# A change to a kernel

A Trainium2 kernel in raw Bass. Each change is traced through the code before it is run; then its result is given, and at the end why.

## The inputs

From the reference program:

~~~python
D_MODEL = 1024
BATCH = 1
SEQ = 512
DEPTH = 2
DEC_BATCH = 8
DEC_SEQ = 8
PAST_LEN = 2048
PAGE_SIZE = 128
N_MIXERS = 2
N_MLSTM = (DEPTH + 1) // 2
N_SWA = DEPTH // 2
MLSTM_HEADS = 4
MLSTM_DV = D_MODEL // MLSTM_HEADS
MLSTM_DK = MLSTM_DV // 2
MLSTM_CHUNK = 64
SWA_HEAD_DIM = 64
SWA_HEADS = D_MODEL // SWA_HEAD_DIM
SWA_KV_HEADS = 4
SWA_GROUP = SWA_HEADS // SWA_KV_HEADS
WINDOW = 128
ROT_DIM = SWA_HEAD_DIM // 4
ROPE_THETA = 500000.0
D_FF = 2816
CONV_W = 3
EPS = 1e-6
kernel_name = 'hybrid_mlstm_swa_convglu_step'
_drawn_inputs = setup_inputs
def setup_inputs(seed: int = 0) -> dict:
    key = jax.random.key(seed)
    ks = jax.random.split(key, 24)
    f32 = jnp.float32
    nrm = lambda k, shape, s: jax.random.normal(k, shape, f32) * s
    w_buf = min(WINDOW, PAST_LEN)
    mlstm_in_width = 2 * MLSTM_HEADS * MLSTM_DK + 2 * MLSTM_HEADS * MLSTM_DV + 2 * MLSTM_HEADS
    swa_in_width = (SWA_HEADS + 2 * SWA_KV_HEADS) * SWA_HEAD_DIM
    b_gates = jnp.concatenate([
        nrm(ks[0], (N_MLSTM, MLSTM_HEADS), 0.1),
        3.0 + nrm(ks[1], (N_MLSTM, MLSTM_HEADS), 0.1)], axis=-1)
    return {
        'x_prompt': nrm(ks[2], (BATCH, SEQ, D_MODEL), 1.0),
        'x_sample': nrm(ks[3], (DEC_BATCH, DEC_SEQ, D_MODEL), 1.0),
        'state_mlstm_C': nrm(ks[4], (N_MLSTM, DEC_BATCH, MLSTM_HEADS, MLSTM_DK, MLSTM_DV), 0.1),
        'state_mlstm_n': nrm(ks[5], (N_MLSTM, DEC_BATCH, MLSTM_HEADS, MLSTM_DK), 0.5),
        'state_mlstm_m': nrm(ks[6], (N_MLSTM, DEC_BATCH, MLSTM_HEADS), 1.0),
        'cache_swa_k': nrm(ks[7], (N_SWA, DEC_BATCH, w_buf, SWA_KV_HEADS, SWA_HEAD_DIM), 1.0),
        'cache_swa_v': nrm(ks[8], (N_SWA, DEC_BATCH, w_buf, SWA_KV_HEADS, SWA_HEAD_DIM), 1.0),
        'state_ffn_conv': nrm(ks[9], (DEPTH, DEC_BATCH, CONV_W - 1, D_FF), 1.0),
        'norm_mix': 1.0 + nrm(ks[10], (DEPTH, D_MODEL), 0.02),
        'norm_ffn': 1.0 + nrm(ks[11], (DEPTH, D_MODEL), 0.02),
        'w_mlstm_in': nrm(ks[12], (N_MLSTM, D_MODEL, mlstm_in_width), D_MODEL ** -0.5),
        'b_mlstm_gates': b_gates,
        'mlstm_head_norm': 1.0 + nrm(ks[13], (N_MLSTM, MLSTM_HEADS * MLSTM_DV), 0.02),
        'w_mlstm_out': nrm(ks[14], (N_MLSTM, MLSTM_HEADS * MLSTM_DV, D_MODEL), (MLSTM_HEADS * MLSTM_DV) ** -0.5),
        'w_swa_qkv': nrm(ks[15], (N_SWA, D_MODEL, swa_in_width), D_MODEL ** -0.5),
        'swa_q_norm': 1.0 + nrm(ks[16], (N_SWA, SWA_HEAD_DIM), 0.02),
        'swa_k_norm': 1.0 + nrm(ks[17], (N_SWA, SWA_HEAD_DIM), 0.02),
        'swa_sinks': nrm(ks[18], (N_SWA, SWA_HEADS), 0.5),
        'w_swa_out': nrm(ks[19], (N_SWA, SWA_HEADS * SWA_HEAD_DIM, D_MODEL), (SWA_HEADS * SWA_HEAD_DIM) ** -0.5),
        'w_ffn_up': nrm(ks[20], (DEPTH, D_MODEL, 2 * D_FF), D_MODEL ** -0.5),
        'ffn_conv_w': nrm(ks[21], (DEPTH, CONV_W, D_FF), CONV_W ** -0.5),
        'ffn_conv_b': nrm(ks[22], (DEPTH, D_FF), 0.02),
        'w_ffn_down': nrm(ks[23], (DEPTH, D_FF, D_MODEL), D_FF ** -0.5),
    }
def setup_inputs(seed=0):
    import zlib
    import numpy as np
    out = dict(_drawn_inputs(seed))
    spreads = {}
    factors = {'mlstm_head_norm': 4.544,
     'swa_q_norm': 8.0,
     'swa_k_norm': 2.834,
     'swa_sinks': 64.0,
     'ffn_conv_b': 4.068}
    for name, (base, spread) in spreads.items():
        noise = np.random.default_rng([zlib.crc32(name.encode()), seed]).standard_normal(out[name].shape)
        drawn = base * np.exp(spread * noise) if base else spread * noise
        out[name] = __import__('jax').numpy.asarray(drawn.astype(out[name].dtype))
    for name, factor in factors.items():
        out[name] = (out[name] * factor).astype(out[name].dtype)
    return out
~~~

## The kernel

This version passes the check below. Parts that the changes do not touch are left out, as marked.

~~~python
import concourse.bass as bass
from concourse import mybir
from contextlib import ExitStack
D = 1024
SEQ = 512
NB, TB = 8, 8
NS = NB * TB
T = SEQ + NS
HALF = T // 2
KD = D // 128
FF = 2816
KF = FF // 128
# ... lines 13 to 49 left out
def build(nc, I, O):
# ... lines 51 to 53 left out
    with ctx:
# ... lines 55 to 107 left out
        GM = sb("GM", [4, T], into=early)
# ... lines 109 to 117 left out
        Cst = sb("Cst", [128, 2, 4, DV + 1], into=ph)
# ... lines 119 to 204 left out
        hsem = {s: sem("head_" + s) for s in ("r", "d", "s", "ss", "es", "ws", "nraw", "nq", "q", "e", "w", "kwm", "u", "c", "num", "cs", "csi",
                                              "sq", "z", "f", "t", "g", "hi", "lo", "sat", "pad", "nin", "so")}
# ... lines 207 to 622 left out
        def _(pe):
# ... lines 624 to 784 left out
                nc.tensor.matmul(PS[:, 1, 0:RW], sel, R16[:, T:T + RW], start=True, stop=True).then_inc(hsem["r"], 1)
                nc.tensor.matmul(PS[:, 0, :], sel, R16[:, 0:SEQ], start=True, stop=False)
                nc.tensor.matmul(PS[:, 0, :].rearrange("p (i t) -> p i t", i=4), ident16[:, :],
                                 cm16[:, :].unsqueeze(1).to_broadcast([128, 4, 128]), start=False,
                                 stop=True).then_inc(hsem["d"], 1)
                for i in range(4):
                    m = nc.tensor.matmul(PS[:, 2, 128 * i:128 * (i + 1)], kT[:, h, 128 * i:128 * (i + 1)],
                                         qT[:, h, 128 * i:128 * (i + 1)], start=True, stop=True)
                m.then_inc(hsem["s"], 1)
            def head_states(h, chunks):
                for i in chunks:
                    if i >= 2:
                        pe.wait_ge(hsem["c"], 4 * h + i - 1)
                    elif h:
                        pe.wait_ge(hsem["f"], h)
                    else:
                        pe.wait_ge(hsem["nraw"], 2)
                    nc.tensor.matmul(PS[:, 4 + i % 2, 0:DV + 1], kw[:, i, 128 * h:128 * (h + 1)], vM[:, i, h, :],
                                     start=True, stop=True).then_inc(hsem["u"], 1)
            def head_old_memories(h):
                hb = h % 2
                pe.wait_ge(hsem["q"], h + 1)
                if h == 0:
                    pe.wait_ge(hsem["ws"], 1)
                pe.wait_ge(dC0[hb], 16 * (h // 2 + 1))
                nc.tensor.matmul(PS[:, 3, 0:DV + 1], wsP[:, h, :], vM[0:NS, 4, h, :], start=True, stop=False,
                                 skip_group_check=True)
                nc.tensor.matmul(PS[:, 3, DV:DV + 1], nqP[:, hb, :], ones[:, 0:1], start=False, stop=False,
                                 skip_group_check=True)
                for s in range(2):
                    for g in range(4):
                        nc.tensor.matmul(PS[32 * g:32 * (g + 1), 3, 0:DV], qsP[:, hb, s, 32 * g:32 * (g + 1)],
                                         C0[:, hb, 4 * s + g, :], start=False, stop=(s == 1), skip_group_check=True)
            def head_values(h):
                hb = h % 2
                pe.wait_ge(hsem["w"], h + 1)
                pe.wait_ge(hsem["c"], 4 * h + 4)
                for i in range(4):
                    out, nq = PS[:, 4 + i // 2, DV * (i % 2):DV * (i % 2 + 1)], PS[:, 3, DV + 1 + i:DV + 2 + i]
                    w = w4[:, hb, 128 * i:128 * (i + 1)]
                    nc.tensor.matmul(out, w, vM[:, i, h, 0:DV], start=True, stop=(i == 0), skip_group_check=True)
                    if i:
                        q = qr[:, hb, 128 * (i - 1):128 * i]
                        nc.tensor.matmul(out, q, Cst[:, hb, i - 1, 0:DV], start=False, stop=True,
                                         skip_group_check=True)
                    m = nc.tensor.matmul(nq, w, ones[:, 0:1], start=True, stop=(i == 0), skip_group_check=True)
                    if i:
                        m = nc.tensor.matmul(nq, q, Cst[:, hb, i - 1, DV:DV + 1], start=False, stop=True,
                                             skip_group_check=True)
                m.then_inc(hsem["num"], 1)
            def head_samples(h, rnd):
                if rnd == 0:
                    pe.wait_ge(free["o"], 2 * h + 2)
                    pe.wait_ge(hsem["kwm"], h + 1)
                else:
                    pe.wait_ge(hsem["csi"], 2 * h + 1)
                for i in range(2):
                    for g in range(2):
                        b = 4 * g + 2 * rnd + i
                        m = nc.tensor.matmul(PS[:, 6 + g, 256 * i:256 * (i + 1)], kwm[32 * g:32 * (g + 1), b, :],
                                             vM[32 * g:32 * (g + 1), 4, h, 0:DV], start=True, stop=True)
                m.then_inc(hsem["cs"], 1)
            def head_turn(h):
                pe.wait_ge(hsem["f"], h + 1)
                if h + 1 < MH:
                    pe.wait_ge(hsem["w"], h + 2)
                    pe.wait_ge(hsem["q"], h + 2)
                long, short = turn_banks(h)
                for e in range(2):
                    for tt in range(4):
                        nc.tensor.transpose(PS[:, long[e], 128 * tt:128 * (tt + 1)],
                                            ftok[:, tt, 128 * e:128 * (e + 1)], ident)
                    m = nc.tensor.transpose(PS[:, short, 128 * e:128 * (e + 1)], ftok[:, 4, 128 * e:128 * (e + 1)], ident)
                m.then_inc(hsem["t"], 1)
            head_scores(0)
            sample_weights()
            for h in range(MH):
                if h:
                    head_scores(h)
                gate_tile(2 * h)
# ... lines 865 to 873 stand in the diff
            def mout_part(u, ks, k_wait=None):
                fm_unit(pe, unit("mout", 0, u), ks, gated, pair(MOUT_PAIR[u]), ks[0] == 0, ks[-1] == KD - 1,
                        k_wait=k_wait, done=(ks[-1] == KD - 1), at=ks[0])
            def gated_ready(k):
                pe.wait_ge(hsem["lo"], k + 1)
            pe.wait_ge(res["mout"][0], 2)
            mout_part(0, range(6), gated_ready)
            pe.wait_ge(hsem["csi"], 2 * MH)
            mout_part(1, range(4))
            pe.wait_ge(hsem["f"], MH)
            nc.tensor.transpose(PS[0:36, 3, 2 * DK:3 * DK], nnew[:, :], ident)
            head_turn(MH - 1)
            def mout_half(hf, ks):
                num, slot, _ = unit("mout", 0, 2)
                pe.wait_ge(lo_ready, num + 1)
                for k in ks:
                    for a, b in THREE:
                        m = nc.tensor.matmul(pair(MOUT_PAIR[2])[:, hf, :], (wH, wL)[a][:, slot, 128 * k:128 * (k + 1)],
                                             gated(b, k)[:, HALF * hf:HALF * (hf + 1)],
                                             start=(k == 0 and (a, b) == THREE[0]),
                                             stop=(k == KD - 1 and (a, b) == THREE[2]))
                return m
            mout_part(1, range(4, 6))
            mout_half(0, range(6))
            mout_part(0, range(6, KD), gated_ready)
            mout_part(1, range(6, KD))
            pe.wait_ge(res["mout"][0], 4)
            mout_half(0, range(6, KD))
            pe.wait_ge(hsem["g"], 2 * MH)
            pe.wait_ge(hsem["nin"], 1)
            mout_half(1, range(KD)).then_inc(unit_used, 1)
            mout_part(3, range(KD))
            for u in range(4):
                pe.wait_ge(res["mout"][0], 4 + u + 1)
                fm_unit(pe, unit("mout", 1, u), range(KD), gated, pair(MOUT_PAIR[u]), True, True)
            pe_ffn(pe, 0)
            def column_sums():
                pe.wait_ge(res["down0"][1], 2 + KD)
                for tt in range(TT):
                    m = nc.tensor.matmul(PS[0:ROWS[tt], 5, tt:tt + 1], sqsum[:, 128 * tt:128 * tt + ROWS[tt]], ones[:, 0:1],
                                         start=True, stop=True)
                m.then_inc(nrm["ps"], 1)
            def group(g):
                kind, args = GROUPS[g]
                pe.wait_ge(asem["trA"], before_group(g))
                if g == 0:
                    pe.wait_ge(dKV, 16 * 7)
                    pe.wait_ge(nrm["rs"], 3)
                if kind == "cache":
                    for q in range(4):
                        J, b = divmod(4 * args + q, NB)
                        m = nc.tensor.transpose(PS[:, group_bank(g), 128 * q:128 * (q + 1)],
                                                Kc[:, b, 128 * J:128 * (J + 1)], ident)
                elif kind == "q":
                    c, tt = args
                    pe.wait_ge(asem["rope"], ROTATED[tt] if c else 2)
                    r = ROWS[tt]
                    for q in range(4):
                        m = nc.tensor.transpose(
                            PS[:, group_bank(g), 128 * q:128 * q + r],
                            qtok[0:r, tt, 512 * c + 128 * q:512 * c + 128 * (q + 1)],
                            ident[0:r, 0:r])
                else:
                    tt = args
                    pe.wait_ge(asem["rope"], 1)
                    r = ROWS[tt]
                    for J in range(2):
                        m = nc.tensor.transpose(PS[:, group_bank(g), 128 * J:128 * J + r],
                                                qtok[0:r, tt, 1024 + 128 * J:1024 + 128 * (J + 1)],
                                                ident[0:r, 0:r])
                m.then_inc(asem["tr"], 1)
            for c in range(3):
                for u in range(4):
                    if c == 2:
                        for g in BEFORE_UNIT[u]:
                            group(g)
                    num, slot, _ = unit("qkv", c, u)
                    pe.wait_ge(lo_ready, num + 1)
                    for tt in range(TT):
                        if u == 0:
# ... lines 954 to 1351 left out
        def _(dve):
# ... lines 1353 to 1438 left out
            chunks = GM[:, 0:SEQ].rearrange("p (i t) -> p i t", t=128)
            nc.vector.tensor_tensor(R[:, T:T + SEQ - 128].rearrange("p (i t) -> p i t", t=128),
                                    chunks[:, 0:3, 127:128].to_broadcast([4, 3, 128]), chunks[:, 1:4, :],
# ... lines 1442 to 1445 left out
            nc.vector.tensor_tensor(WS[:, 0:SEQ].rearrange("p (i t) -> p i t", t=128),
                                    LI[:, 0:SEQ].rearrange("p (i t) -> p i t", t=128),
                                    chunks[:, :, 127:128].to_broadcast([4, 4, 128]), ALU.subtract)
# ... lines 1449 to 1456 left out
                nc.vector.tensor_copy(sel16[32 * part:32 * part + 4, :], const("sel", 4))
            for j in range(4, 8):
                qk_out(j)
            dve.wait_ge(gsem["exps"], 1)
            link("V", dve, nc.vector.tensor_copy(R16[0:4, :], R[:, :]))
            link("V", dve, nc.vector.tensor_tensor(R[:, :], R[:, :], R16[0:4, :], ALU.subtract))
            link("V", dve, nc.vector.tensor_copy(Rm[:, :], R[:, :]))
            nc.vector.tensor_copy(R16[32:36, :], Rm[:, :])
            nc.vector.tensor_tensor(R16[64:68, :], R[:, :], Rm[:, :], ALU.subtract).then_inc(gsem["parts"], 1)
            for c in range(2):
                if c:
                    dve.wait_ge(gsem["tr"], 1)
                    nc.vector.tensor_copy(gcol[:, 0:4, :].rearrange("p a b -> p (a b)"), PS[:, 5, 0:32])
                    nc.vector.tensor_copy(gcol[0:NS, 4, :], PS[0:NS, 5, 32:40])
                    nc.vector.tensor_copy(e1c[:, :, :].rearrange("p a b -> p (a b)"), PS[:, 5, 40:60])
                    nc.vector.tensor_copy(n0T[:, :], PS[:, 5, 64:96]).then_inc(gsem["cols"], 1)
                    dve.wait_ge(gsem["cols"], 1)
                    dve.wait_ge(gsem["m_out"], 32)
                    nc.vector.tensor_copy(cm16[:, :], const("cmask"))
                    nc.vector.tensor_copy(bm16[:, :], const("bmask", NS))
                    for h in range(MH):
                        nc.vector.tensor_scalar(wsm[:, h, :], const("blk", NS), gcol[0:NS, 4, 4 + h:5 + h], None,
                                                ALU.mult)
                    nc.vector.memset(wsP[:, :, :], 0.0)
                    nc.vector.memset(qsP[:, :, :, :], 0.0)
                    nc.vector.memset(nqP[:, :, :], 0.0).then_inc(hsem["pad"], 1)
                for u in range(3):
                    split_dve(dve, ahead(unit("v", c, u)))
                for tt in range(TT):
                    tm_done(dve, "v", c, tt)
                    dst = vM[0:ROWS[tt], tt, 2 * c:2 * c + 2, 0:DV]
                    if tt < TT - 1:
                        m = nc.vector.tensor_scalar(dst, PS[:, tt, :].rearrange("p (h e) -> p h e", h=2),
                                                    xrs[:, tt:tt + 1], 1.0 / WSCALE, ALU.mult, ALU.mult)
                    else:
                        for j, (part, _) in enumerate(tm_parts(tt)):
                            m = nc.vector.tensor_scalar(dst[:, j, :], part, xrs[0:NS, tt:tt + 1], 1.0 / WSCALE,
                                                        ALU.mult, ALU.mult)
                    m.then_inc(free["v"], 1)
                split_dve(dve, ahead(unit("v", c, 3)))
            def spread(a):
                return a.rearrange("p (g s t) -> p s g t", s=4, t=TB)[:, 0:2]
            def by_group(a):
                return a.rearrange("p (s g t) -> p s g t", s=2, t=TB)
            def head_queries(h):
                hb = h % 2
                n0h = n0T[:, :].rearrange("p (s g h) -> p s g h", s=2, h=MH)[:, :, :, h:h + 1]
                dve.wait_ge(hsem["r"], h + 1)
                if h >= 2:
                    dve.wait_ge(hsem["num"], h - 1)
                own = qsP[:, hb, :, :].rearrange("p s (g r t) -> p s g r t", r=4, t=TB)
                for s in range(2):
                    m = nc.vector.tensor_tensor(own[:, s, :, s, :], by_group(qT[:, h, SEQ:T])[:, s],
                                                by_group(PS[:, 1, RW - NS:RW])[:, s], ALU.mult)
                link("V", dve, m)
                nc.vector.tensor_copy(dec[:, hb, 0:3],
                                      PS[:, 1, 0:SEQ - 128].rearrange("p (i t) -> p i t", t=128)[:, :, 127])
                nc.vector.tensor_copy(dec[:, hb, 3:3 + NB], samples(PS[:, 1, RW - NS:RW])[:, :, TB - 1])
                for s in range(2):
                    nc.vector.tensor_tensor(spread(nqP[:, hb, :])[:, s], own[:, s, :, s, :],
                                            n0h[:, s].to_broadcast([128, 4, TB]), ALU.mult)
                nc.vector.tensor_tensor(qr[:, hb, :], qT[:, h, 128:SEQ], PS[:, 1, 0:SEQ - 128],
                                        ALU.mult).then_inc(hsem["q"], 1)
            def head_weights(h):
                hb = h % 2
                dve.wait_ge(hsem["e"], h + 1)
                dve.wait_ge(hsem["s"], h + 1)
                nc.vector.tensor_tensor(w4[:, hb, :], w4[:, hb, :], PS[:, 2, :], ALU.mult).then_inc(hsem["w"], 1)
            def sample_vectors():
                dve.wait_ge(hsem["nraw"], 1)
                nc.vector.tensor_copy(nraw[:, :], PS[:, 4, 0:MH * NB]).then_inc(hsem["nraw"], 1)
            def sample_weights():
                dve.wait_ge(hsem["es"], 1)
                for h in range(MH):
                    m = nc.vector.tensor_tensor(spread(wsP[:, h, :]), by_group(ws64[:, h, :]),
                                                by_group(PS[0:NS, 3, 256 + NS * h:256 + NS * (h + 1)]), ALU.mult)
                m.then_inc(hsem["ws"], 1)
            def head_keys(h):
                if h:
                    dve.wait_ge(hsem["cs"], 2 * h)
# ... lines 1537 to 1548 stand in the diff
                        continue
                    dve.wait_ge(hsem["c"], 4 * h + i)
                    nc.vector.scalar_tensor_tensor(out=Cst[:, hb, i, :], in0=Cst[:, hb, i - 1, :],
                                                   scalar=dec[:, hb, i - 1:i], in1=PS[:, 4 + i % 2, 0:DV + 1],
                                                   op0=ALU.mult, op1=ALU.add).then_inc(hsem["c"], 1)
            def gate_input(t):
                dve.wait_ge(unit_used, SEG0["o"] + t + 1)
                o = so[:, t % 4, :]
                nc.vector.scalar_tensor_tensor(out=halves(o), in0=pair(3), scalar=-1.0 / WSCALE,
                                               in1=halves(rstd[:, :]), op0=ALU.mult, op1=ALU.mult).then_inc(free["o"], 1)
                dve.wait_ge(free["o"], t + 1)
                nc.vector.tensor_scalar(o, o, 88.0, None, ALU.min).then_inc(hsem["sat"], 1)
            def head_normaliser(h):
                dve.wait_ge(hsem["num"], h + 1)
                if h:
                    dve.wait_ge(hsem["f"], h)
                nc.vector.tensor_copy(stat[:, 1, :], PS[:, 3, DV:DV + TT]).then_inc(hsem["nq"], 1)
                dve.wait_ge(hsem["nq"], h + 1)
                link("V", dve, nc.vector.scalar_tensor_tensor(out=stat[:, 1, :], in0=stat[:, 1, :], scalar=EPS,
                                                              in1=stat[:, 1, :], op0=ALU.mult, op1=ALU.mult))
                link("V", dve, nc.vector.scalar_tensor_tensor(out=stat[:, 1, :], in0=e1c[:, :, h], scalar=EPS,
                                                              in1=stat[:, 1, :], op0=ALU.mult, op1=ALU.max))
            def head_stats(h):
                dve.wait_ge(hsem["sq"], h + 1)
                nc.vector.scalar_tensor_tensor(out=stat[:, 2, :], in0=stat[:, 0, :], scalar=1.0 / DV,
                                               in1=stat[:, 1, :], op0=ALU.mult, op1=ALU.add).then_inc(hsem["z"], 1)
            def head_new_memories(h, rnd):
                hb = h % 2
                dve.wait_ge(hsem["cs"], 2 * h + rnd + 1)
                if rnd == 0:
                    n0h = n0T[:, :].rearrange("p (b h) -> p b h", h=MH)[:, :, h]
                    nc.vector.tensor_copy(nnew[:, h:h + 1], Cst[:, hb, 3, DV:DV + 1])
                    link("V", dve, nc.vector.tensor_tensor(nmul[:, :], n0h, dec[:, hb, 3:3 + NB], ALU.mult))
                    nc.vector.tensor_tensor(nnew[:, 4:36].rearrange("p (b h) -> p b h", h=MH)[:, :, h], nmul[:, :],
                                            nraw[:, NB * h:NB * (h + 1)], ALU.add)
                for i in range(2):
                    for g in range(2):
                        b = 4 * g + 2 * rnd + i
                        m = nc.vector.scalar_tensor_tensor(
                            out=C0[:, hb, b, :], in0=C0[:, hb, b, :], scalar=dec[:, hb, 3 + b:4 + b],
                            in1=PS[:, 6 + g, 256 * i:256 * (i + 1)], op0=ALU.mult, op1=ALU.add)
                m.then_inc(hsem["csi"], 1)
            def head_gate(h):
                dve.wait_ge(hsem["t"], h + 1)
                dve.wait_ge(hsem["so"], 2 * h + 2)
                if h:
                    dve.wait_ge(hsem["lo"], 2 * h)
                long, short = turn_banks(h)
                for e in range(2):
                    nw, o = pd[:, 2 * h + e, 4:5], so[:, (2 * h + e) % 4, :]
                    nc.vector.scalar_tensor_tensor(out=hs[:, e, 0:SEQ], in0=PS[:, long[e], :], scalar=nw, in1=o[:, 0:SEQ],
                                                   op0=ALU.mult, op1=ALU.mult)
                    for s in range(2):
                        m = nc.vector.scalar_tensor_tensor(
                            out=by_group(hs[:, e, SEQ:T])[:, s], in0=spread(PS[:, short, 128 * e:128 * (e + 1)])[:, s],
                            scalar=nw, in1=by_group(o[:, SEQ:T])[:, s], op0=ALU.mult, op1=ALU.mult)
                    m.then_inc(hsem["g"], 1)
            def head_low(h):
                for e in range(2):
                    dve.wait_ge(hsem["hi"], 2 * h + e + 1)
                    nc.vector.tensor_tensor(gated(1, 2 * h + e), hs[:, e, :], gated(0, 2 * h + e),
                                            ALU.subtract).then_inc(hsem["lo"], 1)
            dve.wait_ge(gsem["kts"], 1)
            dve.wait_ge(hsem["pad"], 1)
            for h in range(MH):
                head_queries(h)
                if h == 0:
                    sample_vectors()
                head_weights(h)
                if h == 0:
# ... lines 1619 to 1631 stand in the diff
                head_new_memories(h, 1)
                head_stats(h)
            head_gate(MH - 1)
            head_low(MH - 1)
            dve.wait_ge(hsem["lo"], 2 * MH)
            dve_fm_res(dve, "mout", 1, 2, MOUT_PAIR)
            dve_ffn(dve, 0)
            def norm_rope(c):
                nh = 8 if c else 4
                c0 = 512 * QKV[c]
                x = qtok[:, :, c0:c0 + 64 * nh]
                x4 = x.rearrange("p t (h d) -> p t h d", d=HD)
                nc_ = nc.vector
                dve.wait_ge(free["qkv"], TT * (c + 2))
                out = rss[:, :, 0:nh]
                if c:
                    out = out.rearrange("p t (g a) -> p t a g", a=2)
                for tt in range(TT):
                    s = sqx(tt)[0:ROWS[tt], 0:64 * nh]
                    if c:
                        s = s.rearrange("p (a g d) -> p a g d", a=2, d=HD)
                    else:
                        s = s.rearrange("p (h d) -> p h d", d=HD)
                    m = nc_.tensor_reduce(out[0:ROWS[tt], tt], s, AX.X, ALU.add)
                m.then_inc(asem["rss"], 1)
                yield
                dve.wait_ge(asem["rs"], c + 1)
                link("V", dve, nc_.tensor_tensor(x4, x4, rss[:, :, 0:nh].unsqueeze(3).to_broadcast([128, TT, nh, HD]),
                                                 ALU.mult))
                yield
                if c == 0:
                    for tt in range(TT):
                        m = nc_.tensor_tensor(x4[:, tt, :, :], x4[:, tt, :, :],
                                              qw[:, 1, :].unsqueeze(1).to_broadcast([128, nh, HD]), ALU.mult)
                    link("V", dve, m)
                    yield
                lo, hi = x4[:, :, :, 0:8], x4[:, :, :, 8:16]
                turned = [rt[:, q, :, 0:8 * nh].rearrange("p t (h d) -> p t h d", d=8) for q in range(4)]
                for q, (u, name) in enumerate(((lo, "cos"), (hi, "sin"), (hi, "cos"), (lo, "sin"))):
                    table = qturn[:, q] if c else const(name).rearrange("p (t d) -> p t d", d=8)
                    m = nc_.tensor_tensor(turned[q], u, table.unsqueeze(2).to_broadcast([128, TT, nh, 8]), ALU.mult)
                link("V", dve, m)
                nc_.tensor_tensor(lo, turned[0], turned[1], ALU.subtract)
                m = nc_.tensor_tensor(hi, turned[2], turned[3], ALU.add)
                m.then_inc(asem["rope"], 1)
                yield
            def squares_summed(tt):
                src = sqx(tt)[0:ROWS[tt], 0:512].rearrange("p (a g d) -> p a g d", a=2, d=HD)
                return nc.vector.tensor_reduce(rss[0:ROWS[tt], tt, :].rearrange("p (g a) -> p a g", a=2), src,
                                               AX.X, ALU.add)
            def rotate(t0, t1):
                x4 = qtok[:, t0:t1, 512 * QKV[2]:512 * QKV[2] + 512].rearrange("p t (h d) -> p t h d", d=HD)
                if t1 == TT:
                    x = x4[0:NS, 0]
                    link("V", dve, nc.vector.tensor_tensor(x, x, rss[0:NS, 4, :].unsqueeze(2).to_broadcast([NS, 8, HD]),
                                                           ALU.mult))
                lo, hi = x4[:, :, :, 0:8], x4[:, :, :, 8:16]
                turned = [rt[:, q, t0:t1, 0:64].rearrange("p t (h d) -> p t h d", d=8) for q in range(4)]
                for q, u in enumerate((lo, hi, hi, lo)):
                    m = nc.vector.tensor_tensor(turned[q], u, qturn[:, q, t0:t1].unsqueeze(2)
                                                .to_broadcast([128, t1 - t0, 8, 8]), ALU.mult)
                link("V", dve, m)
                nc.vector.tensor_tensor(lo, turned[0], turned[1], ALU.subtract)
                nc.vector.tensor_tensor(hi, turned[2], turned[3], ALU.add).then_inc(asem["rope"], 1)
            dve.wait_ge(asem["cz"], 2)
            dve.wait_ge(dKV, 16 * 7)
            dve.wait_ge(asem["kz"], 16 * TB)
            nc.vector.tensor_scalar(nsinkb[:, :], sinkb[:, :], -1.0, None, ALU.mult)
            nc.vector.tensor_scalar(nsinkr[:, :], sinkr[:, :], -1.0, None, ALU.mult)
            for q, (name, w0) in enumerate((("cos", 0), ("sin", 8), ("cos", 8), ("sin", 0))):
                m = nc.vector.tensor_tensor(qturn[:, q], const(name).rearrange("p (t d) -> p t d", d=8),
                                            qw[:, 0, w0:w0 + 8].unsqueeze(1).to_broadcast([128, TT, 8]), ALU.mult)
            link("V", dve, m)
            steps = iter(())
            for c in range(3):
                next(steps, None)
                if c == 2:
                    for _ in steps:
                        pass
                for u in range(3 if c == 2 else 4):
# ... lines 1712 to 1799 left out
        def _(sp):
# ... lines 1801 to 1814 left out
            def tm(name, w, c0, chunks):
                with sp.Fori(0, chunks) as c:
# ... lines 1817 to 2014 left out
    I = {n: nc.dram_tensor("in_" + n, a.shape, f32, kind="ExternalInput").ap() for n, a in arrays.items()}
# ... lines 2016 to 2019 left out
~~~

## The check

Each version is built for the chip and then run in the instruction-level simulator with its race detector on. The run must end, and the outputs must be finite and agree with the reference within bounds. A version can fail by a data race, a semaphore race, a deadlock, NaN or inf, wrong values, a read of memory that it has not written, or a refusal by the build. The simulator fills memory that was never written with NaN and refuses most reads of bytes that still belong to an earlier tile. The race detector takes semaphore waits and drains, with what follows from them, as order. Queue order serves between TensorE's matmuls and transposes, except in the row-tile case below; on another engine it does not order a compute instruction's write after an earlier compute instruction's read, whatever the distance. It also counts as data races, when nothing orders them, two engines on one PSUM bank and 32-partition quadrant, reads included; two matmuls from different row tiles of one tiling mode into one bank and quadrant; and two Pool instructions in which different Q7 cores both read or both write the same 16 partitions, the cores being counted from each operand's start partition. A wait on an engine's compute instruction covers its earlier compute instructions. Most reads of SBUF or PSUM bytes last written under another tensor's name are refused, padding included.

## Change 1, to the kernel above

~~~diff
--- before.py
+++ after.py
@@ -865,9 +865,11 @@
                 head_states(h, (0, 1))
                 if h:
                     head_turn(h - 1)
-                head_states(h, (2, 3))
+                    head_states(h, (2, 3))
                 gate_tile(2 * h + 1)
                 head_old_memories(h)
+                if h == 0:
+                    head_states(h, (2, 3))
                 head_samples(h, 0)
                 head_values(h)
                 head_samples(h, 1)
@@ -1537,12 +1539,12 @@
                 nc.vector.tensor_tensor(kwm[:, :, :], kts[:, 128 * h:128 * (h + 1)].unsqueeze(1).to_broadcast([NS, NB, DK]),
                                         wsm[:, h, :].unsqueeze(2).to_broadcast([NS, NB, DK]), ALU.mult) \
                     .then_inc(hsem["kwm"], 1)
-            def head_states(h):
+            def head_states(h, chunks):
                 hb = h % 2
                 dve.wait_ge(hsem["q"], h + 1)
                 if h >= 2:
                     dve.wait_ge(c_out[hb], 32 * (h // 2))
-                for i in range(4):
+                for i in chunks:
                     dve.wait_ge(hsem["u"], 4 * h + i + 1)
                     if i == 0:
                         nc.vector.tensor_copy(Cst[:, hb, 0, :], PS[:, 4, 0:DV + 1]).then_inc(hsem["c"], 1)
@@ -1619,13 +1621,16 @@
                     sample_weights()
                 head_keys(h)
                 gate_input(2 * h)
-                head_states(h)
+                head_states(h, range(4) if h else (0, 1))
                 if h:
                     head_gate(h - 1)
                 split_dve(dve, ahead(unit("o", h // 2, 2 * (h % 2))))
                 if h:
                     head_low(h - 1)
                 gate_input(2 * h + 1)
+                if h == 0:
+                    head_states(h, (2, 3))
+                    dve.wait_ge(hsem["c"], 4)
                 head_new_memories(h, 0)
                 split_dve(dve, ahead(unit("o", h // 2, 2 * (h % 2) + 1)))
                 head_normaliser(h)
~~~

### Trace

1. The hunks, in diff order.
 - PE loop, lines 865-873: for h = 0, `head_states(h, (2, 3))` moves from before `gate_tile(2 * h + 1)` to after `head_old_memories(h)`. For h >= 1 it sits inside `if h:`, right after `head_turn(h - 1)`. Touches banks 4 and 5 and semaphores u and c.
 - DVE `head_states` takes `chunks` in place of `range(4)`. Touches Cst, banks 4 and 5, u and c.
 - DVE loop: h = 0 runs chunks (0, 1), later (2, 3) after `gate_input(1)`, then adds `dve.wait_ge(hsem["c"], 4)`. h >= 1 keeps `range(4)`.

2. Order on PE, h = 0: scores, `sample_weights`, `gate_tile(0)`, states 0 and 1, `gate_tile(1)`, `head_old_memories(0)`, states 2 and 3, `head_samples(0, 0)`, `head_values(0)`, `head_samples(0, 1)`. For h = 1, 2 and 3 the order is states (0, 1), `head_turn`, states (2, 3), `gate_tile`, old memories: the same sequence as before. Only the first head differs.

3. Order on DVE, h = 0: queries, `sample_vectors`, weights, `sample_weights`, keys, `gate_input(0)`, states 0 and 1, a split, `gate_input(1)`, states 2 and 3, the wait for c at 4, `head_new_memories(0, 0)`. Head 1 runs `range(4)`, so c goes 5, 6, 7, 8 as before; head 3 ends at 16.

4. Can the two engines lock each other?
 - PE state 0 waits `hsem["nraw"]` at 2, met by `sample_vectors`; u becomes 1, and state 1 makes it 2.
 - DVE waits u >= 1 and copies chunk 0, c = 1; then u >= 2 and its own c >= 1, so c = 2.
 - DVE does the split, then `dve.wait_ge(unit_used, SEG0["o"] + 2)`, which needs `gate_tile(1)`. PE reaches that tile without chunks 2 or 3, so this wait does not depend on them.
 - PE then needs q >= 1, ws >= 1 and `dC0[0]` >= 16. DVE raised q and ws before keys; the DMA supplies the third.
 - PE state 2 waits c >= 1 and state 3 waits c >= 2, both met. u becomes 3 and 4, DVE raises c to 3 and 4.
 - `head_samples(0, 0)` waits `free["o"]` at 2, which `gate_input(1)` raised earlier on DVE, and kwm at 1, raised in keys.
 - `head_values(0)` waits c >= 4; DVE then waits cs >= 1, raised just before.
 No cycle appears in the printed lines. With the moves on only one side there would be one: DVE at u >= 3 before `gate_input(1)`. Both sides moved together, though `head_samples` still follows the states on PE and DVE reads cs only after them.

5. Could an unseen ACT or DMA wait on c close a cycle? The bodies of `gate_tile`, the ACT queue and the store queue are left out. Nothing printed makes a supplier of `gate_tile(1)` wait for c at 3 or 4, so no failure is derived there.

6. Banks 4 and 5: is a state tile overwritten while read? Chunk 2 writes bank 4 after c >= 1, the copy of chunk 0 out of it; chunk 3 writes bank 5 after c >= 2, the read of chunk 1. DVE reads chunk 2 after u >= 3 and chunk 3 after u >= 4. During the read of chunk 2 PE writes bank 5, a separate bank. `head_values` writes both only after c >= 4. The nraw data in bank 4 columns 0 to 31 was read before nraw reached 2. These orders hold.

7. Does `head_old_memories` now lose the cover of c >= 2? It writes bank 3. The last DVE read there for h = 0 is in `sample_weights`, whose last instruction raises ws; PE waits `pe.wait_ge(hsem["ws"], 1)`. Its operands wsP, nqP and qsP are covered by ws and by q, whose increment sits on the last instruction of `head_queries`. `start=True` in bank 3 clears bits only in that bank, as the Trainium skill's PSUM page states, and the state matmuls now issued after it target banks 4 and 5. The open sums in bank 3 survive to the `head_values` columns exactly as before.

8. Does `gate_tile(1)` lose cover? It writes `pair(3)`, which `gate_input(0)` reads. Earlier, c >= 1 on PE came from an instruction after `gate_input(0)` on DVE, so it also implied that read was over. Now nothing printed between `head_states(0, (0, 1))` and `gate_tile(1)` gives that. The definition is left out, including any wait on `free["o"]`; that counter is raised on the read of `pair(3)` itself, and `head_samples` waits on it explicitly at 2h + 2. Not decided by printed lines, but the counter is built for exactly this release.

9. DVE read after write in `head_new_memories(0, 0)`: it reads `Cst[:, hb, 3, DV:DV + 1]`. The Trainium skill's VectorE page says the drain does not make such a read safe. Formerly the wait `free["o"]` in `gate_input(1)` followed the states and covered them; now it precedes chunks 2 and 3. The added `dve.wait_ge(hsem["c"], 4)` follows the increment of chunk 3 and covers it. For h >= 1 `gate_input(2 * h + 1)` still follows the states.

10. Chain inside DVE: chunk 2 waits c >= 2, chunk 3 waits c >= 3, so each reads a finished Cst row; dec is covered by q >= 1, waited again at entry. In `gate_input(1)` the write to so[:, 1] and the wait on `free["o"]` at 2 are unchanged. The C0 update needs dec and the C0 load; PE waited for dC0 before the matmuls that raise cs, so that order reaches DVE through cs.

11. Semaphores: only DVE raises c and only PE raises u in the printed lines, each in order, and totals are unchanged (4 per head). The wait for c at 4 cannot be met by a different increment. The row-tiled `head_samples` writes banks 6 and 7 after `free["o"]` at 2, untouched by the move. No new buffer, shape or operand appears.

12. Weighing: no fault is derived. The riskiest new access is the read of Cst chunk 3 in `head_new_memories(0, 0)`, closed by `dve.wait_ge(hsem["c"], 4)`. The residual risk is the left-out body of `gate_tile` and waits on other queues. The forecast is a pass.

Verdict before the run: it passes the check (chance of passing: 82 in 100).

### Result

The version passed the check.

## Why change 1 passed

A near version failed with a data race:

~~~text
RaceCondition: Single-core race (core 0)
READ(Cst) without proper synchronization with prior op WRITE(Cst) which is DVE instruction #126, but this READ is only synchronized with DVE instructions through #125.
Prior Instruction I-7823 : DVE TensorScalarPtr wait:S[head_c]>=3 out=[dt.float32@Cst_set+771:[[2056, 128], [1, 257]]] in=[dt.float32@Cst_set+514:[[2056, 128], [1, 257]], dt.float32@dec_set+2:[[22, 128], [1, 1]], dt.float32@PS_set+2560:[[4096, 128], [1, 257]]] op0=AluOpType.mult reverse0=False op1=AluOpType.add reverse1=False apply_transpose=False is_tensor_scalar_addr=False is_scalar_tensor_tensor=True is_tensor_tensor_scan=False negate_second_output=False  update:S[head_c]++1
[cut]
~~~

From that version to this one:

~~~diff
--- before.py
+++ after.py
@@ -1631,4 +1631,5 @@
                 if h == 0:
                     head_states(h, (2, 3))
+                    dve.wait_ge(hsem["c"], 4)
                 head_new_memories(h, 0)
                 split_dve(dve, ahead(unit("o", h // 2, 2 * (h % 2) + 1)))
~~~

The place most likely to break is the first read in `head_new_memories(0, 0)`: `nc.vector.tensor_copy(nnew[:, h:h + 1], Cst[:, hb, 3, DV:DV + 1])`. Chunk 3's `scalar_tensor_tensor` writes that row on the same engine. The rule, from the Trainium skill's VectorE page, is that the drain between two Vector instructions does not make a read after a write safe; a semaphore wait does.

Before the change `gate_input(2 * h + 1)` stood between the two, and its `dve.wait_ge(free["o"], t + 1)` waits on a later instruction of the same engine, which covers the earlier Cst write. For h = 0 the change puts chunks 2 and 3 after that wait. `dve.wait_ge(hsem["cs"], 2 * h + rnd + 1)` does not replace it: `head_samples(0, 0)` is issued before `head_values(0)`, whose wait for c at 4 comes later on PE.

The added `dve.wait_ge(hsem["c"], 4)` is met only once chunk 3 has raised c to 4. The near version lacks only this line. Its message names I-7823, which waits `head_c` >= 3 and writes Cst at offset 771 = 3 × 257, chunk 3, and says the READ is synchronized only through DVE #125 while the write is #126. The reading instruction is cut; it is likely that copy.

On a chip. No chip run of this version is shown, and a pass in the simulator leaves that open.

The trace in hindsight. The forecast was right. Step 9 decided it: it named the read of chunk 3, the lost cover of `free["o"]` and the wait that replaces it; the near run bears it out. Step 4 is false by the printed lines in "With the moves on only one side there would be one": with only PE moved, states 2 and 3 raise u to 3 and 4 without waiting for `gate_input(1)`, and with only DVE moved, they wait for c at 1 and 2, both met before `gate_input(1)`. Steps 5 and 8 rested on left-out lines; the pass settles both doubts for the simulator.

To carry over. When a block of Vector writes moves past a semaphore wait on the same engine, check whether that wait was what covered a later read of the written rows, and look for a wait on the writer's own increment in its place.
